# A change to a kernel

A Trainium2 kernel in raw Bass. Each change is traced through the code before it is run; then its result is given, and at the end why.

## The inputs

From the reference program:

~~~python
D_MODEL = 1024
BATCH = 1
SEQ = 512
DEPTH = 2
HEAD_DIM = 64
N_HEADS_A = D_MODEL // (2 * HEAD_DIM)
N_HEADS_B = D_MODEL // (2 * HEAD_DIM)
N_KV_B = N_HEADS_B // 4
N_HEADS_C = D_MODEL // HEAD_DIM
WINDOW_B = 128
DILATION_PAIRS = ((128, 1), (512, 4), (2048, 16))
BLOCK = 128
D_FF = 4 * D_MODEL
EPS = 1e-6
EVEN_IN_WIDTH = 3 * N_HEADS_A * HEAD_DIM + N_HEADS_B * HEAD_DIM + 2 * N_KV_B * HEAD_DIM
EVEN_MIX_WIDTH = (N_HEADS_A + N_HEADS_B) * HEAD_DIM
ODD_IN_WIDTH = 3 * N_HEADS_C * HEAD_DIM + N_HEADS_C
ODD_MIX_WIDTH = N_HEADS_C * HEAD_DIM
CHUNK = 64
MEM_LEN = 256
N_A_LAYERS = DEPTH // 2
N_B_LAYERS = DEPTH - N_A_LAYERS
MEM_HEADS = 4
MEM_HEAD_DIM = 64
MEM_W = MEM_HEADS * MEM_HEAD_DIM
MAIN_W = D_MODEL - MEM_W
CONV_W = MAIN_W
CONV_K = 3
DIFF_HEAD_DIM = 64
DIFF_HEADS = MAIN_W // (2 * DIFF_HEAD_DIM)
DIFF_QK = DIFF_HEADS * DIFF_HEAD_DIM
ROPE_DIM = DIFF_HEAD_DIM // 4
ROPE_THETA = 500000.0
D_FF_2 = 4 * D_MODEL
Q_BLOCK = 128
SUBLN_EPS = 1e-5
def setup_inputs(seed=0):
    out = dict(first_inputs(seed))
    for name, value in second_inputs(seed + 1).items():
        if name != "x":
            out[name + "_2"] = value
    return out
def setup_inputs(seed=0):
    import zlib
    import numpy as np
    out = dict(_drawn_inputs(seed))
    spreads = {}
    factors = {'g_mix': 4.006,
     'a_q_gain': 8.0,
     'a_k_gain': 8.0,
     'b_q_gain': 8.0,
     'b_k_gain': 8.0,
     'c_q_gain': 8.0,
     'c_k_gain': 8.0,
     'norm_mix_2': 4.42,
     'norm_mlp_2': 29.199,
     'b_q_norm_2': 200.0,
     'b_lam_2': 7.976,
     'b_subln_2': 200.0,
     'kv_norm_2': 200.0,
     'k_norm_2': 200.0,
     'mem_norm_2': 38.057,
     'mem_q_norm_2': 51.21,
     'mem_k_norm_2': 36.452,
     'b_sinks': 64.0}
    for name, (base, spread) in spreads.items():
        noise = np.random.default_rng([zlib.crc32(name.encode()), seed]).standard_normal(out[name].shape)
        drawn = base * np.exp(spread * noise) if base else spread * noise
        out[name] = __import__('jax').numpy.asarray(drawn.astype(out[name].dtype))
    for name, factor in factors.items():
        out[name] = (out[name] * factor).astype(out[name].dtype)
    return out
~~~

## The kernel

This version passes the check below. Parts that the changes do not touch are left out, as marked.

~~~python
import numpy as np
import concourse.bass as bass
from concourse import mybir
from contextlib import ExitStack
F32 = mybir.dt.float32
F32R = mybir.dt.float32r
BF16 = mybir.dt.bfloat16
ALU = mybir.AluOpType
ACT = mybir.ActivationFunctionType
AX = mybir.AxisListType
P = 128
D = 1024
SEQ = 512
MEM = 256
FF = 4096
KT = D // P
TB = SEQ // P
HD = 64
# ... lines 19 to 23 left out
RING = 8
# ... lines 25 to 27 left out
C_IDENT, C_MEAN, C_DELTA, C_LOGW, C_WIN, C_TRI, C_CAUSAL, C_CHUNK, C_COS, C_SIN = (
    0, 128, 256, 768, 1280, 1536, 2048, 2176, 2304, 2336)
C_ALL = 2368
# ... lines 31 to 33 left out
V_SUB = 98
# ... lines 35 to 68 left out
        self.heads = heads
# ... lines 70 to 72 left out
        self.scale = scale
# ... lines 74 to 82 left out
        self.forget = kw.get("forget", False)
        self.heads = kw.get("heads", [])
        self.diff = kw.get("diff", False)
# ... lines 86 to 88 left out
    def __init__(self, qs, ks, row, keys, v, tile=None, base=0, piece=None,
                 shared=None, bias=None, slope=0.0, mask=None, sink=None, forget=None):
        self.qs, self.ks = qs, ks
# ... lines 92 to 95 left out
        self.piece = piece
        self.bias, self.slope, self.mask, self.sink, self.forget = bias, slope, mask, sink, forget
        self.inverse = {}
        self.lo = [k[0] for k in keys]
        self.n = [P * (k[1] - k[0]) for k in keys]
        self.at_p = [sum(self.n[:i]) for i in range(TB)]
# ... lines 102 to 108 left out
def build(nc, w_all, w_f, x_t, mem_t, consts_d, vecs_d, out_t):
    ctx = ExitStack()
    with ctx:
        def sb(name, shape, dt=F32, where=ctx):
            return where.enter_context(nc.sbuf_tensor(name, shape, dt))
        def sem(name):
            return ctx.enter_context(nc.semaphore(name))
        xT = sb("xT", [P, KT, SEQ])
# ... lines 117 to 119 left out
        cst = sb("cst", [P, C_ALL])
# ... lines 121 to 124 left out
        norm_r = sb("norm_r", [P, 4, SEQ], F32R, only)
        only.close()
        rms_bc = sb("rms_bc", [P, SEQ])
        ssum = sb("ssum", [P, SEQ])
        sqb = sb("sqb", [P, 2, SEQ])
        wf_in = sb("wf_in", [P, P])
        wf_hi = sb("wf_hi", [P, P], F32R)
        wf_lo = sb("wf_lo", [P, P], F32R)
        c_hi = sb("c_hi", [16, SEQ], F32R)
        c_lo = sb("c_lo", [16, SEQ], F32R)
# ... lines 135 to 141 stand in the diff
        inv = sb("inv", [P, 32])
        newt = sb("newt", [P, 32])
        hsum = sb("hsum", [P, 32])
# ... lines 145 to 151 left out
        esink = sb("esink", [P, 16])
        nsink = sb("nsink", [P, 8])
        lam = sb("lam", [P, 8])
        h_hi = sb("h_hi", [P, KT, SEQ], F32R)
        h_lo = sb("h_lo", [P, KT, SEQ], F32R)
        only = ExitStack()
        hid_hi = sb("hid_hi", [P, HID, SEQ], F32R, only)
        hid_lo = sb("hid_lo", [P, HID, SEQ], F32R, only)
        relu = sb("relu", [P, 2, SEQ], F32, only)
        hsq = sb("hsq", [P, 2, SEQ], F32, only)
# ... lines 162 to 168 left out
        vN = arena[:, 8192:12288].rearrange("p (b n) -> p b n", b=TB)
        vD = arena[:, 8192:11264].rearrange("p (b n) -> p b n", b=TB)
        uP = arena[:, 8192:8192 + 6 * 514].rearrange("p (j n) -> p j n", j=6)
        rope_t = arena[:, 11264:12288].rearrange("p (k n) -> p k n", k=4)
        tn = arena[:, 12288:16384].rearrange("p (a b n) -> p a b n", a=2, b=TB)
# ... lines 174 to 179 stand in the diff
        mean_w = cst[:, C_MEAN:C_MEAN + P]
        s_in = [sem(f"s_in{i}") for i in range(6)]
        s_load = [sem(f"s_load{i}") for i in range(PAIRS)]
# ... lines 183 to 205 left out
        s_max = sem("s_max")
        s_prob = sem("s_prob")
        s_pn = sem("s_pn")
# ... lines 209 to 217 left out
        s_wf = sem("s_wf")
        s_fmm = sem("s_fmm")
# ... lines 220 to 225 stand in the diff
        s_clo = sem("s_clo")
        s_set = sem("s_set")
# ... lines 228 to 234 left out
        def v_to(first):
            return lambda b, w: vN[:, b, first:first + w]
        ATT = -(HD ** -0.5)
        stages = []
        stages.append(Stage("proj", norm="mem", mem=True, groups=[
            Group("N", heads=4, gains=((0, 4, f"mk{l}"),), qk=[mem_kT[:, l, c, :] for c in range(2)],
                  v=(lambda l: lambda b, w: mem_v[:, l, b, :])(l)) for l in range(2)]))
        stages.append(Stage("proj", norm="mix0", groups=[
            Group("N", heads=8, gains=((0, 8, "aq"),), qk=tiles(qT, 0, 4), scale=ATT),
            Group("N", heads=8, gains=((0, 8, "ak"),), qk=tiles(kT, 0, 4)),
            Group("N", heads=8, gains=((0, 8, "bq"),), qk=tiles(qT, 4, 4), scale=ATT),
# ... lines 246 to 252 left out
        def v_from(tensor, first, width=HD):
            return lambda j: tensor[:, j, first:first + width]
        heads = [Head([rows(qT, h // 2, HD * (h % 2))], [rows(kT, h // 2, HD * (h % 2))], HD * (h % 2), causal,
                      v_from(vN, HD * h), h // 2, HD * (h % 2), bias="dilated", slope=slopes[8 + h])
                 for h in range(8)]
        heads += [Head([rows(qT, 4 + h % 4, HD * (h // 4))], [rows(kT, 4, HD * (h // 4))], HD * (h // 4), near,
                       v_from(vN, 512 + HD * (h // 4)), 4 + h // 2, HD * (h % 2), bias="window",
                       slope=slopes[h], sink=h, shared=h // 4) for h in range(8)]
        stages.append(Stage("attn", heads=heads))
        stages.append(Stage("out"))
        stages.append(Stage("mlp", norm="mlp0"))
        stages.append(Stage("proj", norm="mix1", forget=True, groups=[
            Group("N", heads=8, gains=((0, 8, "cq"),), qk=tiles(qT, 0, 4), scale=ATT),
            Group("N", heads=8, gains=((0, 8, "cq"),), qk=tiles(qT, 4, 4), scale=ATT),
            Group("N", heads=8, gains=((0, 8, "ck"),), qk=tiles(kT, 0, 4)),
            Group("N", heads=8, gains=((0, 8, "ck"),), qk=tiles(kT, 4, 4)),
# ... lines 269 to 275 stand in the diff
            return [Head([rows(qT, 6 + h // 2, HD * (h % 2))],
                         [mem_kT[HD * (h % 2):HD * (h % 2) + HD, layer, h // 2, :]], HD * (h % 2), [(0, 2)] * TB,
                         (lambda l, h: lambda j: mem_v[:, l, j, HD * h:HD * h + HD])(layer, h),
                         6 + h // 2, HD * (h % 2)) for h in range(4)]
        c_t = [("c", j) for j in range(6)] + [("h", j) for j in range(6)] + [("b", j) for j in range(6)]
        stages.append(Stage("proj", norm="mixb0", rbc=True, groups=[
            Group("T", t=c_t[0:4]),
            Group("N", width=256, heads=4, gains=((0, 4, "mq0"),), qk=tiles(qT, 6, 2), scale=ATT),
            Group("T", t=c_t[4:8]), Group("T", t=c_t[8:12]),
            Group("T", t=c_t[12:16]), Group("T", width=256, t=c_t[16:18])]))
        stages.append(Stage("attn", heads=memory_heads(0), z=6))
        stages.append(Stage("out"))
        stages.append(Stage("mlp", norm="mlpb0"))
        stages.append(Stage("proj", norm="mixb1", groups=[
            Group("N", heads=8, gains=((0, 8, "dq"),), rope=8, qk=tiles(qT, 0, 4), scale=ATT),
            Group("N", heads=8, gains=((0, 4, "dq"), (4, 4, "mq1")), rope=4, qk=tiles(qT, 4, 4), scale=ATT)]))
        stages.append(Stage("proj", norm="kv", groups=[
            Group("N", heads=8, gains=((0, 8, "dk"),), rope=8, qk=tiles(kT, 0, 4)),
            Group("N", heads=4, gains=((0, 4, "dk"),), rope=4, qk=tiles(kT, 4, 2),
                  v=lambda b, w: vD[:, b, 0:w]),
            Group("N", v=lambda b, w: vD[:, b, 256:256 + w])]))
# ... lines 297 to 309 stand in the diff
        at = dict(tile=0, group=0, free=0, hin=0, sq=0, stat=0, var=0, bc=0, t=0, tra=0, trv=0, rn=0,
                  sm=0, unit=0, head=0, split=0, k2=0, pt=0, pta=0, ptv=0, hid=0, tr=0)
        carry = None
        x_free = 0
        for n, s in enumerate(stages):
# ... lines 315 to 326 left out
            if s.kind == "proj":
# ... lines 328 to 331 left out
                for g in s.groups:
# ... lines 333 to 339 left out
                    if g.heads:
                        if g is s.groups[-1]:
# ... lines 342 to 347 left out
                        at["tra"] += (len(g.qk) + 1) // 2
                        at["trv"] += len(g.qk) // 2
# ... lines 350 to 357 stand in the diff
                        at["ptv" if j % 2 else "pta"] += 1
                        h.copied.append((s_ptv, at["ptv"]) if j % 2 else (s_pta, at["pta"]))
                    h.splits = []
                    for m in range(len(h.qs)):
# ... lines 362 to 364 left out
                        same = bool(old) and h.shared is not None and old[1] == h.shared
                        at["k2"] += not same
                        h.splits.append(dict(copies=at["k2"], same=same, slot=s.slots[u % len(s.slots)], ready=at["split"],
                                             used=old[0] if old else None))
                        units.append((h.sm0 + (TB - 1) * len(h.qs) + m + 1, h.shared))
                    at["sm"] += TB * len(h.qs)
                    at["unit"] += TB
                    at["head"] += 1
                    if h.piece is None and h.base:
                        at["hin"] += 1
                        h.hin = at["hin"] + min(place + 2, s.z)
# ... lines 376 to 395 left out
        class Order:
            def __init__(self, eng, step):
                self.eng, self.step, self.n, self.last = eng, step, {}, None
            def do(self, ins, signal=None):
                self.last = signal or self.step
                ins.then_inc(self.last, 1)
                self.n[id(self.last)] = self.n.get(id(self.last), 0) + 1
            def mark(self):
                return self.last, self.n[id(self.last)]
            def sync(self):
                self.eng.wait_ge(self.last, self.n[id(self.last)])
# ... lines 407 to 475 left out
        def _(pe):
            mm = nc.tensor.matmul
            passes = ((0, 0), (0, 1), (1, 0))
            def bank(group, b):
                return ps[4 * (group % 2) + b]
            def wait_weights(n, i=None, d=0):
                pe.wait_ge(s_wlo, n + 1 if i is None else i * d + (n + 1))
            def group_mm(s, g, k, slot, part, first, last):
                w = (w_hi, w_lo)
                h = (hid_hi, hid_lo) if s.mem else (h_hi, h_lo)
                ins = None
                for b in range(g.blocks):
                    out = bank(g.grp, b)
                    for n, (a, m) in enumerate(passes):
                        st, en = first and n == 0, last and n == 2
                        if g.form == "T":
                            ins = mm(out[:, :], w[a][:, slot, part * 256 + b * P:part * 256 + b * P + P],
                                     h[m][:, k, :], start=st, stop=en)
                        else:
                            ins = mm(out[:, 0:g.width], h[a][:, k, b * P:(b + 1) * P],
                                     w[m][:, slot, part * 256:part * 256 + g.width], start=st, stop=en)
                return ins
            def stat_mm(s, to):
                ins = None
                for b in range(2 if s.mem else TB):
                    ins = mm(to[:, b:b + 1], ssum[:, b * P:(b + 1) * P], mean_w[:, 0:1], start=True, stop=True)
                ins.then_inc(s_stat, 1)
            def bc_mm(to):
                for b in range(TB):
                    ins = mm(to[:, b * P:(b + 1) * P], mean_w, rms_bc[:, b * P:(b + 1) * P],
                             start=True, stop=True)
                ins.then_inc(s_bc, 1)
            def transposes(g):
                pe.wait_ge(s_t, g.t0 + 1)
                pe.wait_ge(s_free, g.free0 + g.blocks)
                for c in range(len(g.qk)):
                    for b in range(g.blocks):
                        ins = nc.tensor.transpose(bank(g.grp, c)[:, b * P:(b + 1) * P],
                                                  tn[:, g.grp % 2, b, c * P:(c + 1) * P], ident)
                ins.then_inc(s_tr, 1)
            def proj(s):
                A = s.at
                other = s.groups[0].grp + 1
                for gi, g in enumerate(s.groups):
# ... lines 520 to 536 left out
                    for j in range(g.slots):
                        wait_weights(g.tile0 + j)
                        for part in range(parts):
# ... lines 540 to 542 left out
                            ins = group_mm(s, g, k, (g.tile0 + j) % RING, part, k == 0, k == KT - 1)
                        ins.then_inc(s_used, 1)
# ... lines 545 to 561 left out
                    if gi == 0 and s.forget:
                        pe.wait_ge(s_wf, 1)
                        for b in range(TB):
                            for k in range(KT):
                                for n, (a, m) in enumerate(passes):
                                    fm = mm(bank(other, 2)[:, b * 16:(b + 1) * 16],
# ... lines 568 to 574 left out
            def attention(s):
# ... lines 576 to 578 left out
                pe.wait_ge(s_trv, A["trv"])
                if s.heads[0].forget is not None:
                    pe.wait_ge(s_clo, 1)
# ... lines 582 to 591 stand in the diff
                    pe.wait_ge(s_qklo, d["ready"])
                    pe.wait_ge(s_k2, d["copies"])
# ... lines 594 to 606 stand in the diff
                    if h.idx > A["head"]:
                        before = s.heads[h.idx - A["head"] - 1]
                        if j < len(before.queries):
                            pe.wait_ge(*before.copied[j])
                    for n, i in enumerate(h.queries[j]):
                        a = h.at_p[i] + (j - h.lo[i]) * P
                        ins = nc.tensor.transpose(ps[3 + j][:, n * P:(n + 1) * P], prob[:, h.idx % 2, a:a + P], ident)
                    ins.then_inc(s_pt, 1)
                def free_output(h):
                    if h.idx > A["head"]:
                        before = s.heads[h.idx - A["head"] - 1]
                        if before.piece is not None:
                            pe.wait_ge(s_o, before.piece + 1)
                        else:
                            pe.wait_ge(s_hlo, before.hin)
                def piece_values(h):
# ... lines 623 to 625 left out
                    for i in range(TB):
                        for k in range(i + 1):
                            a = h.at_t[k] + (i - k) * P
                            ins = mm(ps[7][:, i * P:(i + 1) * P], probT[:, h.idx % 2, a:a + P], h.v(k),
                                     start=k == 0, stop=k == i)
                    ins.then_inc(s_pv, 1)
                def values(pair, j):
# ... lines 633 to 637 left out
                    if len(pair[0].queries[0]) == TB:
                        for h in pair:
                            q = h.queries[j]
                            t = probT[:, h.idx % 2, h.at_t[j]:h.at_t[j] + P * len(q)]
                            ins = mm(ps[7][h.base:h.base + HD, q[0] * P:SEQ], h.v(j), t, start=j == 0, stop=last)
                            if last:
                                ins.then_inc(s_pv, 1)
                    elif last:
                        for i in range(TB):
                            for k in range(pair[0].lo[i], i + 1):
                                for h in pair:
                                    a = h.at_t[k] + (i - k) * P
                                    ins = mm(ps[7][h.base:h.base + HD, i * P:(i + 1) * P], h.v(k),
                                             probT[:, h.idx % 2, a:a + P], start=k == h.lo[i], stop=k == i)
                                    if i == k == TB - 1:
                                        ins.then_inc(s_pv, 1)
                for n in range(len(s.heads) + 2):
                    new = s.heads[n] if n < len(s.heads) else None
                    mid = s.heads[n - 1] if 0 <= n - 1 < len(s.heads) else None
                    old = s.heads[n - 2] if n >= 2 else None
                    score = [(i, m) for i in range(TB) for m in range(len(new.qs))] if new else []
                    if old is None or (old.piece is None and not old.base):
                        value = []
                    elif old.piece is not None:
                        value = [lambda: piece_values(old)]
                    else:
# ... lines 664 to 669 stand in the diff
                                        (("s", 1), ("v", 1), ("s", 1), ("v", 1), ("s", 1), ("v", 9), ("t", 9), ("s", 9))):
                        for _ in range(count):
                            if what == "s" and score:
                                scores(new, *score.pop(0))
                            elif what == "v" and value:
# ... lines 675 to 680 stand in the diff
                pe.wait_ge(s_hlo, A["hin"])
                if s.prev.diff:
                    pe.wait_ge(s_y, 1)
                    for c in range(6):
                        if c >= 4:
                            pe.wait_ge(s_hlo, A["hin"] + c - 4 + 1)
                        for b in range(TB):
                            ins = nc.tensor.transpose(bank(g0 + 1, c % 4)[:, b * P:(b + 1) * P],
                                                      pieces[c // 2][:, b, (c % 2) * P:(c % 2) * P + P], ident)
                        ins.then_inc(s_tr, 1)
                for gi in range(2):
                    for j in range(KT):
                        n = A["tile"] + gi * 8 + j
                        wait_weights(n)
                        if s.prev.diff:
                            pe.wait_ge(s_hlo, A["hin"] + (min(j + 1, 6) if gi == 0 else 6))
                        for b in range(4):
                            for m, (a, c) in enumerate(passes):
                                ins = mm(bank(g0 + gi, b)[:, :], (w_hi, w_lo)[a][:, n % RING, b * P:(b + 1) * P],
                                         (h_hi, h_lo)[c][:, j, :], start=j == 0 and m == 0,
                                         stop=j == KT - 1 and m == 2)
                        ins.then_inc(s_used, 1)
            def mlp(s):
                A = s.at
                g0 = A["group"]
                with pe.Fori(0, HALVES) as i:
                    for gi in range(MLP_GROUPS):
                        up = gi < 4
                        base = 8 * gi if up else 32 + 16 * (gi - 4)
                        for j in range(8 if up else 16):
# ... lines 711 to 717 left out
                            src = (h_hi, h_lo) if up else (hid_hi, hid_lo)
                            for b in range(4):
# ... lines 720 to 723 left out
                                for m, (a, c) in enumerate(passes):
                                    ins = mm(bank(g0 + gi, b)[:, :], (w_hi, w_lo)[a][:, n % RING, b * P:(b + 1) * P],
                                             src[c][:, j, :], start=j == 0 and m == 0,
                                             stop=j == (7 if up else 15) and m == 2)
                            ins.then_inc(s_used, 1)
# ... lines 729 to 744 left out
        def _(act):
# ... lines 746 to 749 left out
            act.dma_start(cst[:], consts_d).then_inc(s_in[0], 16)
# ... lines 751 to 763 left out
            def norm_input(s, tiles):
# ... lines 765 to 770 left out
                for j in tiles:
                    if s.x_free:
                        act.wait_ge(s_free, s.x_free - KT + j + 1)
                    do(nc.scalar.activation(hi_lo(s)[0][:, j, 0:m], x[:, j, 0:m], ACT.Copy,
                                            scale=vec[:, g + j:g + j + 1]), s_hhi)
# ... lines 776 to 785 left out
            def transposed(g):
                for c in range(0, len(g.qk), 2):
                    act.wait_ge(s_tr, g.tr0 + 1)
                    do(nc.scalar.activation(g.qk[c], ps[4 * (g.grp % 2) + c][:, 0:P * g.blocks], ACT.Copy,
                                            scale=g.scale), s_tra)
            def proj(s):
# ... lines 792 to 809 left out
                for gi, g in enumerate(s.groups):
                    split_to(g.end + RING)
                    if not g.heads or (g is s.groups[-1]):
# ... lines 813 to 817 left out
                if s.forget:
                    act.wait_ge(s_cmm, 1)
                    do(nc.scalar.activation(c_hi[:], ps[4 * ((s.groups[5].grp + 1) % 2)][0:16, :], ACT.Copy), s_chi)
            def attention(s):
                A = s.at
                split_to(A["tile"] + RING)
                def exps(h, i):
                    unit = h.unit0 + i
                    for m in range(len(h.qs)):
                        sm = h.sm0 + i * len(h.qs) + m
                        col = slice(sm % 16, sm % 16 + 1)
                        act.wait_ge(s_max, sm + 1)
                        if m == 1:
                            dst = sqb[:, unit % 2, 0:h.n[i]]
                            if unit - 2 >= A["unit"]:
                                act.wait_ge(s_pn, unit - 1)
                        else:
                            dst = prob[:, h.idx % 2, h.at_p[i]:h.at_p[i] + h.n[i]]
                            if h.idx - 2 >= A["head"]:
                                old = s.heads[h.idx - 2 - A["head"]]
                                act.wait_ge(s_pt, old.pt0 + len(old.queries))
# ... lines 839 to 847 stand in the diff
                    for j in range(0, len(h.queries), 2):
                        act.wait_ge(s_pt, h.pt0 + j + 1)
                        w = P * len(h.queries[j])
                        do(nc.scalar.activation(probT[:, h.idx % 2, h.at_t[j]:h.at_t[j] + w], ps[3 + j][:, 0:w],
                                                ACT.Copy), s_pta)
                def output(h):
                    if h.piece is not None:
                        act.wait_ge(s_pv, h.idx + 1)
                        p = pieces[h.piece // 2][:, :, (h.piece % 2) * P:(h.piece % 2) * P + P]
                        do(nc.scalar.activation(p, ps[7][:, :].rearrange("p (b d) -> p b d", b=TB), ACT.Copy), s_o)
                    elif h.base:
                        act.wait_ge(s_pv, h.idx + 1)
                        do(nc.scalar.activation(h_hi[:, h.tile, :], ps[7][:, :], ACT.Copy), s_hhi)
                def split_hi(h):
                    for m, d in enumerate(h.splits):
                        q2, k2, _ = d["slot"]
                        own = slice(h.row, h.row + HD)
                        if d["used"]:
                            act.wait_ge(s_score, d["used"])
                        do(nc.scalar.activation(q2[own, :], h.qs[m], ACT.Copy), s_act if not d["same"] else s_qkhi)
                        if not d["same"]:
                            do(nc.scalar.activation(k2[own, 0:h.ks[m].shape[-1]], h.ks[m], ACT.Copy), s_qkhi)
                act.wait_ge(s_free, A["free"])
                act.wait_ge(s_used, A["tile"])
                act.wait_ge(s_trv, A["trv"])
# ... lines 873 to 878 stand in the diff
                        split_hi(s.heads[n + 1])
                    for i in range(3 if new else 0):
                        exps(new, i)
                    if n >= 2:
                        output(s.heads[n - 2])
                    if 0 <= n - 1 < len(s.heads):
# ... lines 885 to 890 stand in the diff
                            square(A["sq"] + k, pieces[k // 2][:, 2 * (k % 2):2 * (k % 2) + 2, :]
                                   .rearrange("p b n -> p (b n)"))
                    if s.diff and n == 9:
                        take_root(A["var"], 24)
                    if n < s.z:
                        act.wait_ge(s_used, A["tile"])
                        act.wait_ge(s_z, n + 1)
                        do(nc.scalar.activation(h_hi[:, n, :], qT[:, n, :], ACT.Copy), s_hhi)
            def out_proj(s):
                A = s.at
                split_to(A["tile"] + RING)
                if s.prev.diff:
                    for c in range(6):
                        act.wait_ge(s_tr, A["tr"] + c + 1)
                        do(nc.scalar.activation(h_hi[:, c, :], ps[4 * ((A["group"] + 1) % 2) + c % 4][:, :], ACT.Copy,
                                                scale=vec[:, V_SUB:V_SUB + 1]), s_hhi)
# ... lines 907 to 942 left out
        def _(dve):
            order = Order(dve, s_dve)
            do, sync = order.do, order.sync
            vt, vs, stt, tt = (nc.vector.tensor_tensor, nc.vector.tensor_scalar,
                               nc.vector.scalar_tensor_tensor, nc.vector.tensor_tensor)
            def norm_input(s, tiles):
                A = s.at
                x, m = source(s)
                hi, lo = hi_lo(s)
# ... lines 952 to 988 left out
            def forget_gates(s):
                bank = ps[4 * ((s.groups[0].grp + 1) % 2) + 2]
# ... lines 991 to 1000 left out
            def heads(s, g):
# ... lines 1002 to 1017 left out
                for b in range(nb):
                    bank = ps[4 * par + b]
# ... lines 1020 to 1053 left out
            def features(g):
                for n, (kind, j) in enumerate(g.t):
                    bank = ps[4 * (g.grp % 2) + n]
# ... lines 1057 to 1079 left out
            def proj(s):
# ... lines 1081 to 1106 left out
                if s.forget:
                    dve.wait_ge(s_chi, 1)
                    do(tt(c_lo[:], ps[4 * ((s.groups[5].grp + 1) % 2)][0:16, :], c_hi[:].bitcast(F32),
                          ALU.subtract), s_clo)
            def attention(s):
# ... lines 1112 to 1114 left out
                dve.wait_ge(s_used, A["tile"])
                sync()
                def row_min(h, i):
# ... lines 1118 to 1138 stand in the diff
                            do(tt(low, low, nsink[:, h.sink:h.sink + 1], ALU.min), s_max)
                def invert(h, i):
                    sm = h.sm0 + i * len(h.qs)
                    dve.wait_ge(s_prob, sm + len(h.qs))
                    c = [slice((sm + m) % 16, (sm + m) % 16 + 1) for m in range(len(h.qs))]
                    if h.sink is not None:
                        do(tt(den[:, c[0]], den[:, c[0]], esink[:, c[0]], ALU.add))
# ... lines 1146 to 1149 left out
                def normalise(h, i):
                    sm = h.sm0 + i * len(h.qs)
                    c = [slice((sm + m) % 16, (sm + m) % 16 + 1) for m in range(len(h.qs))]
                    p1 = prob[:, h.idx % 2, h.at_p[i]:h.at_p[i] + h.n[i]]
                    dve.wait_ge(*h.inverse[i])
                    if len(c) == 1:
                        do(vs(p1, p1, rden[:, c[0]], None, ALU.mult), s_pn)
                        return
                    do(tt(esink[:, c[1]], rden[:, c[1]], lam[:, 4:5], ALU.mult))
                    do(vs(p1, p1, rden[:, c[0]], None, ALU.mult))
                    sync()
                    do(stt(p1, sqb[:, (h.unit0 + i) % 2, 0:h.n[i]], esink[:, c[1]], p1, ALU.mult, ALU.add), s_pn)
                def copies(h):
                    if len(h.queries) > 1 and h.idx - 2 >= A["head"]:
                        dve.wait_ge(s_pv, h.idx - 1)
                    for j in range(1, len(h.queries), 2):
                        dve.wait_ge(s_pt, h.pt0 + j + 1)
                        w = P * len(h.queries[j])
                        do(nc.vector.tensor_copy(probT[:, h.idx % 2, h.at_t[j]:h.at_t[j] + w], ps[3 + j][:, 0:w]), s_ptv)
                def make_bias(h):
                    w, log = (512, C_LOGW) if h.bias == "dilated" else (256, C_WIN)
                    if h.idx - 2 >= A["head"]:
                        dve.wait_ge(s_max, h.sm0 - TB)
                    do(stt(bias_t[:, h.idx % 2, 0:w], cst[:, C_DELTA + 512 - w:C_DELTA + 512], h.slope,
                           cst[:, log:log + w], ALU.mult, ALU.add))
                def key_again(h):
                    for m, d in enumerate(h.splits):
                        if not d["same"]:
                            if d["used"]:
                                dve.wait_ge(s_score, d["used"])
                            do(nc.vector.tensor_copy(d["slot"][1][HD - h.row:2 * HD - h.row, 0:h.ks[m].shape[-1]],
                                                     h.ks[m]), s_k2)
                hin = [A["hin"]]
                def low_part(tile, src):
                    hin[0] += 1
# ... lines 1185 to 1197 stand in the diff
                    old = s.heads[n - 2] if n >= 2 else None
                    if new:
                        row_min(new, 0)
                    if mid:
                        invert(mid, 3)
                    if new:
                        row_min(new, 1)
                    if mid:
                        normalise(mid, 3)
                    if new:
                        invert(new, 0)
                        row_min(new, 2)
                        normalise(new, 0)
                        invert(new, 1)
                    if old and old.piece is None and old.base:
                        low_part(old.tile, ps[7][:, :])
                    if mid:
                        copies(mid)
                    if new:
                        normalise(new, 1)
# ... lines 1218 to 1224 stand in the diff
                    if s.diff and n == 8:
                        for k in range(6):
                            q = A["sq"] + k
                            dve.wait_ge(s_sq, q + 1)
                            do(nc.vector.tensor_reduce(hsum[:, 4 * k:4 * k + 4],
                                                       sqb[:, q % 2, :].rearrange("p (h d) -> p h d", d=P),
                                                       axis=AX.X, op=ALU.add), s_sqc)
                        sync()
                        do(vs(var[:, 0:24], hsum[:, 0:24], 1.0 / P, SUBLN_EPS, ALU.mult, ALU.add), s_var)
                    if s.diff and n == 9:
                        rsqrt(hsum[:, 0:24], A["var"], 24)
                        do(vs(newt[:, 0:24], hsum[:, 0:24], 1.0 - LAM_INIT, None, ALU.mult))
                        sync()
                        for k, piece in enumerate(pieces):
                            y = piece.rearrange("p b n -> p (b n)").rearrange("p (h d) -> p h d", d=P)
                            do(tt(y, y, newt[:, 8 * k:8 * k + 8].unsqueeze(2).to_broadcast([P, 8, P]), ALU.mult),
# ... lines 1241 to 1260 left out
            def mlp(s):
                A = s.at
                for half in range(HALVES):
# ... lines 1264 to 1269 left out
                    for u in range(4):
                        dve.wait_ge(s_used, t0 + 8 * (u + 1))
                        for b in range(4):
# ... lines 1273 to 1275 left out
                            do(stt(relu[:, t % 2], ps[4 * ((A["group"] + u) % 2) + b][:, :], 0.0, rms_bc[:],
                                   ALU.max, ALU.mult), s_free)
# ... lines 1278 to 1291 left out
            dve.wait_ge(s_in[0], 16)
            dve.wait_ge(s_in[1], 16)
# ... lines 1294 to 1300 stand in the diff
                a = V_LAM + 128 * n
                do(tt(fz[:, 0:64], vec[:, a:a + 64], vec[:, a + 64:a + 128], ALU.mult))
                sync()
                do(nc.vector.tensor_reduce(lam[:, n:n + 1], fz[:, 0:64], axis=AX.X, op=ALU.add), s_set if n else None)
                sync()
            for s in stages:
                if s.forget:
# ... lines 1308 to 1310 left out
                if s is stages[0]:
# ... lines 1312 to 1314 left out
                    do(vs(lam[:, 4:5], lam[:, 5:6], -LAM_INIT, None, ALU.add))
# ... lines 1316 to 1390 left out
~~~

## The check

Each version is built for the chip and then run in the instruction-level simulator with its race detector on. The run must end, and the outputs must be finite and agree with the reference within bounds. A version can fail by a data race, a semaphore race, a deadlock, NaN or inf, wrong values, a read of memory that it has not written, or a refusal by the build. The simulator fills memory that was never written with NaN and refuses most reads of bytes that still belong to an earlier tile.

## Change 1, to the kernel above

~~~diff
--- before.py
+++ after.py
@@ -135,7 +135,6 @@
         ident_r = sb("ident_r", [P, 16], F32R)
         ident_b = sb("ident_b", [P, P], BF16)
         causal_b = sb("causal_b", [P, P], BF16)
-        chunk_b = sb("chunk_b", [P, P], BF16)
         rn = sb("rn", [P, TB])
         var = sb("var", [P, 32])
         root = sb("root", [P, 32])
@@ -174,6 +173,8 @@
         prob = arena[:, 12288:14848].rearrange("p (a n) -> p a n", a=2)
         probT = arena[:, 14848:17408].rearrange("p (a n) -> p a n", a=2)
         bias_t = arena[:, 17408:18432].rearrange("p (a n) -> p a n", a=2)
+        bias_f = cst[:, C_DELTA:C_DELTA + 2 * SEQ].rearrange("p (a n) -> p a n", a=2)
+        bias_c = ssum
         pieces = [arena[:, a:a + 1024].rearrange("p (b n) -> p b n", b=TB) for a in (7168, 11264, 17408)]
         ps = [ctx.enter_context(nc.psum_tensor(f"ps{i}", [P, 512], F32)) for i in range(8)]
         ident = cst[:, C_IDENT:C_IDENT + P]
@@ -220,6 +221,8 @@
         s_fabs = sem("s_fabs")
         s_fln = sem("s_fln")
         s_flog = sem("s_flog")
+        s_fbc = sem("s_fbc")
+        s_fb = sem("s_fb")
         s_cmm = sem("s_cmm")
         s_z = sem("s_z")
         s_chi = sem("s_chi")
@@ -269,7 +272,7 @@
             Group("N", v=v_to(0)), Group("N", v=v_to(512))]))
         stages.append(Stage("attn", heads=[
             Head([rows(qT, h // 2, HD * (h % 2))], [rows(kT, h // 2, HD * (h % 2))], HD * (h % 2), causal,
-                 v_from(vN, HD * h), h // 2, HD * (h % 2), mask=causal_b, forget=h) for h in range(16)]))
+                 v_from(vN, HD * h), h // 2, HD * (h % 2), mask=causal_b, bias="forget", forget=h) for h in range(16)]))
         stages.append(Stage("out"))
         stages.append(Stage("mlp", norm="mlp1"))
         def memory_heads(layer):
@@ -297,13 +300,13 @@
         stages.append(Stage("attn", diff=True, heads=[
             Head([rows(qT, 3 * n + h // 2, HD * (h % 2)) for n in range(2)],
                  [rows(kT, 3 * n + h // 2, HD * (h % 2)) for n in range(2)], HD * (h % 2), causal,
-                 v_from(vD, P * h, P), piece=h, mask=chunk_b) for h in range(6)] + memory_heads(1)))
+                 v_from(vD, P * h, P), piece=h, bias="chunk") for h in range(6)] + memory_heads(1)))
         stages.append(Stage("out"))
         stages.append(Stage("mlp", norm="mlpb1", last=True))
         tiles_r = arena_r[:].rearrange("p a (b n) -> p (a b) n", b=2)
         for s in stages:
             if s.kind == "attn":
-                two = 13 if s.heads[0].bias else 34
+                two = 13 if s.heads[0].bias == "dilated" else 34
                 free = ([t[:, j, :] for j in range(6) for t in (h_hi, h_lo)] if s.diff else
                         [norm_r[:, j, :] for j in range(4)] + [tiles_r[:, two + j, :] for j in range(2)])
                 s.slots = [free[n:n + 3] for n in range(0, len(free), 3)]
@@ -350,8 +353,17 @@
                 assert not carry or stages[n + 1].kind == "proj"
             elif s.kind == "attn":
                 units = []
+                uses = []
+                def take(freed):
+                    uses.append(freed)
+                    k = len(uses) - 1
+                    return k % 3, uses[k - 3] if k >= 3 else None
                 for place, h in enumerate(s.heads):
                     h.sm0, h.unit0, h.idx, h.pt0 = at["sm"], at["unit"], at["head"], at["pt"]
+                    if h.bias == "forget":
+                        h.fb = place + 1
+                        h.fbank = take((s_fb, h.fb))
+                    h.bank = [take((s_max if h.bias else s_prob, h.sm0 + k + 1)) for k in range(TB * len(h.qs))]
                     h.copied = []
                     for j in range(len(h.queries)):
                         at["pt"] += 1
@@ -582,10 +594,11 @@
                 def scores(h, i, m):
                     sm = h.sm0 + i * len(h.qs) + m
                     n, first = h.n[i], h.lo[i] * P
-                    out = ps[sm % 3]
-                    if sm - 3 >= A["sm"]:
-                        pe.wait_ge(s_prob, sm - 3 + 1)
-                    plain = h.mask is None and h.forget is None
+                    at_bank, freed = h.bank[sm - h.sm0]
+                    out = ps[at_bank]
+                    if freed:
+                        pe.wait_ge(*freed)
+                    plain = h.mask is None
                     d = h.splits[m]
                     q2, k2, klo = d["slot"]
                     own = slice(h.row, h.row + HD)
@@ -594,13 +607,16 @@
                     mm(out[:, 0:n], q2[:, i * P:(i + 1) * P], k2[:, first:first + n], start=True, stop=False)
                     ins = mm(out[:, 0:n], q2[own, i * P:(i + 1) * P], klo[own, first:first + n],
                              start=False, stop=plain)
-                    if h.forget is not None:
-                        sel = ident_r[0:16, h.forget:h.forget + 1].to_broadcast([16, P])
-                        for c in (c_hi, c_lo):
-                            ins = mm(out[:, 0:n], sel, c[:, 0:n], start=False, stop=False)
                     if h.mask is not None:
                         ins = mm(out[:, n - P:n], ident_b[:], h.mask[:], start=False, stop=True)
                     ins.then_inc(s_score, 1)
+                def forget_bias(h):
+                    at_bank, freed = h.fbank
+                    if freed:
+                        pe.wait_ge(*freed)
+                    sel = ident_r[0:16, h.forget:h.forget + 1].to_broadcast([16, P])
+                    mm(ps[at_bank][:, :], sel, c_hi[:], start=True, stop=False)
+                    mm(ps[at_bank][:, :], sel, c_lo[:], start=False, stop=True).then_inc(s_fbc, 1)
                 def turn(h, j):
                     if j == 0:
                         pe.wait_ge(s_pn, h.unit0 + TB)
@@ -664,6 +680,8 @@
                         pair = (s.heads[n - 3], old)
                         value = [(lambda pair, j: lambda: values(pair, j))(pair, j) for j in range(len(old.queries))]
                     turns = list(range(len(mid.queries))) if mid else []
+                    if n == 0 and new.bias == "forget":
+                        forget_bias(new)
                     many = len(score) > TB
                     for what, count in ((("s", 3), ("v", 1), ("s", 1), ("v", 1), ("s", 1), ("v", 9), ("s", 1), ("t", 1),
                                          ("s", 1), ("t", 9), ("s", 9)) if many else
@@ -675,6 +693,8 @@
                                 value.pop(0)()
                             elif what == "t" and turns:
                                 turn(mid, turns.pop(0))
+                    if n + 1 < len(s.heads) and s.heads[n + 1].bias == "forget":
+                        forget_bias(s.heads[n + 1])
             def out_proj(s):
                 A = s.at
                 g0 = A["group"]
@@ -839,9 +859,14 @@
                         if h.sink is not None:
                             do(nc.scalar.activation(esink[:, col], nsink[:, h.sink:h.sink + 1],
                                                     ACT.Exp, scale=-1.0, bias=mneg[:, col]))
-                        src = dst if h.bias is not None else ps[sm % 3][:, 0:h.n[i]]
+                        src = dst if h.bias is not None else ps[h.bank[sm - h.sm0][0]][:, 0:h.n[i]]
                         do(nc.scalar.activation(dst, src, ACT.Exp, scale=-1.0, bias=mneg[:, col],
                                                 accum_out=den[:, col]), s_prob)
+                def forget_copy(h):
+                    act.wait_ge(s_fbc, h.fb)
+                    if h.fb > 2:
+                        act.wait_ge(s_max, h.sm0 - TB)
+                    do(nc.scalar.activation(bias_f[:, h.idx % 2], ps[h.fbank[0]][:, :], ACT.Copy), s_fb)
                 def copies(h):
                     if h.idx - 2 >= A["head"]:
                         act.wait_ge(s_pv, h.idx - 1)
@@ -873,6 +898,8 @@
                 act.wait_ge(s_sqc, A["sq"])
                 sync()
                 split_hi(s.heads[0])
+                if s.heads[0].bias == "forget":
+                    forget_copy(s.heads[0])
                 for n in range(len(s.heads) + 2):
                     new = s.heads[n] if n < len(s.heads) else None
                     if n + 1 < len(s.heads):
@@ -885,6 +912,8 @@
                         copies(s.heads[n - 1])
                     if new:
                         exps(new, 3)
+                    if n + 1 < len(s.heads) and s.heads[n + 1].bias == "forget":
+                        forget_copy(s.heads[n + 1])
                     if s.diff and n == 8:
                         act.wait_ge(s_pn, s.heads[6].unit0)
                         for k in range(6):
@@ -1118,21 +1147,31 @@
                     n = h.n[i]
                     bias = None
                     if h.bias:
-                        w = 512 if h.bias == "dilated" else 256
-                        bias = bias_t[:, h.idx % 2, w - (i + 1 - h.lo[i]) * P:w]
+                        w = 256 if h.bias == "window" else 512
+                        if h.bias == "forget":
+                            dve.wait_ge(s_fb, h.fb)
+                            bias = bias_f[:, h.idx % 2, 0:n]
+                        else:
+                            bias = (bias_c if h.bias == "chunk" else bias_t[:, h.idx % 2])[:, w - n:w]
                     for m in range(len(h.qs)):
                         sm = h.sm0 + i * len(h.qs) + m
                         low = mneg[:, sm % 16:sm % 16 + 1]
                         dve.wait_ge(s_score, sm + 1)
-                        src = ps[sm % 3][:, 0:n]
+                        src = ps[h.bank[sm - h.sm0][0]][:, 0:n]
                         if bias is None:
                             do(nc.vector.tensor_reduce(low, src, axis=AX.X, op=ALU.min), s_max)
                             continue
                         if h.idx - 2 >= A["head"]:
                             old = s.heads[h.idx - 2 - A["head"]]
                             dve.wait_ge(s_pt, old.pt0 + len(old.queries))
+                        dst = prob[:, h.idx % 2, h.at_p[i]:h.at_p[i] + n]
+                        if m == 1:
+                            unit = h.unit0 + i
+                            dst = sqb[:, unit % 2, 0:n]
+                            if unit - 2 >= A["unit"]:
+                                dve.wait_ge(s_pn, unit - 1)
                         do(nc.vector.tensor_tensor_reduce(
-                            out=prob[:, h.idx % 2, h.at_p[i]:h.at_p[i] + n], in0=src, in1=bias, scale=1.0, scalar=3e38,
+                            out=dst, in0=src, in1=bias, scale=1.0, scalar=3e38,
                             op0=ALU.add, op1=ALU.min, accum_out=low), None if h.sink is not None else s_max)
                         if h.sink is not None:
                             sync()
@@ -1185,13 +1224,17 @@
                     dve.wait_ge(s_hhi, hin[0])
                     do(tt(h_lo[:, tile, :], src, h_hi[:, tile, :].bitcast(F32), ALU.subtract), s_hlo)
                 key_again(s.heads[0])
-                if s.heads[0].bias:
+                if s.heads[0].bias == "dilated":
                     make_bias(s.heads[0])
+                    sync()
+                if s.diff:
+                    do(nc.vector.memset(bias_c[:, 0:SEQ - P], 0.0))
+                    do(nc.vector.tensor_copy(bias_c[:, SEQ - P:SEQ], cst[:, C_CHUNK:C_CHUNK + P]))
                     sync()
                 for n in range(len(s.heads) + 2):
                     new = s.heads[n] if n < len(s.heads) else None
                     mid = s.heads[n - 1] if 0 <= n - 1 < len(s.heads) else None
-                    if n and new and new.bias:
+                    if n and new and new.bias in ("dilated", "window"):
                         sync()
                     if n + 1 < len(s.heads):
                         key_again(s.heads[n + 1])
@@ -1218,7 +1261,7 @@
                         invert(new, 2)
                         row_min(new, 3)
                         normalise(new, 2)
-                        if n + 1 < len(s.heads) and new.bias:
+                        if n + 1 < len(s.heads) and new.bias in ("dilated", "window"):
                             make_bias(s.heads[n + 1])
                     if n < s.z:
                         low_part(n, qT[:, n, :])
@@ -1294,7 +1337,6 @@
             dve.wait_ge(s_in[5], 16)
             do(nc.vector.tensor_copy(ident_b[:], ident))
             do(nc.vector.tensor_copy(causal_b[:], cst[:, C_CAUSAL:C_CAUSAL + P]))
-            do(nc.vector.tensor_copy(chunk_b[:], cst[:, C_CHUNK:C_CHUNK + P]))
             do(nc.vector.tensor_copy(ident_r[:], cst[:, 0:16]))
             do(vs(nsink[:], vec[:, V_SINK:V_SINK + 8], -1.0, None, ALU.mult), s_set)
             for n in range(2):
~~~

### Trace

1. The diff, hunk by hunk:
 - `chunk_b` goes (256 bytes per partition).
 - `bias_f` is a two-slot view of `cst` columns 256..1280. `bias_c` names `ssum`.
 - New semaphores `s_fbc`, `s_fb`.
 - Forget heads gain `bias="forget"` and keep their mask. The six diff heads swap their mask for `bias="chunk"`.
 - The slot choice `two` tests for `"dilated"`.
 - `take` rotates PSUM banks 0..2 and records each use's releasing semaphore.
 - PE: `scores` uses `h.bank`. `forget_bias` makes a bank of broadcast c, before the loop body at n=0 and then at the end of each trip.
 - ACT: `forget_copy` moves that bank to `bias_f`. `exps` uses the new bank index.
 - DVE: `row_min` gets bias sources, a second destination in `sqb` for m=1, and a wait on `s_pn`. There is a memset and copy into `bias_c`, and `make_bias` is restricted. The `chunk_b` fill is removed.

2. Does `bias_f` destroy constants still needed? Columns 256..1280 are `C_DELTA` and `C_LOGW`. The printed reader is `make_bias`, used by dilated and window heads, all in the first attention stage. The first forget copy comes a whole stage later, behind `s_free`, `s_used` and `s_trv`. Identity (0..128), mean (128..256), window (1280) and causal (2048) columns are untouched. No printed later reader is harmed.

3. Bank rotation in the forget stage. Uses per head are one bias and four scores. Head 0: bias k=0, scores k=1..4. Head 1: bias k=5, scores k=6..9. PE issues the same order: `forget_bias(new)` at n=0, four scores, then `forget_bias(s.heads[n + 1])` after the trip. Use 3 waits for use 0, which is `(s_fb, 1)`. Use 5 takes bank 2 after use 2, released by `s_max` at head 0's second score. Use 8 takes bank 2 after `(s_fb, 2)`. With a bias, the score bank is read by DVE's reduce only, because ACT then takes `src = dst`. `s_max` is therefore the right release. For memory heads ACT reads PSUM, and `s_prob` is used. The last head, place 15, has bias k=75 in bank 0 and waits for k=72. The table matches.

4. Can the forget stage stall? ACT's `forget_copy(s.heads[0])` waits `s_fbc` >= 1, and PE issues that before its first score. For head 1, ACT copies after `exps(new, 3)`. PE supplies the bias after trip 0, whose turns are empty. DVE's `row_min` of head 1 waits `s_fb` >= 2, with all of head 0's `row_min` calls already issued. In trip 1, PE issues three scores, then the turns. The turns need `s_pn` for head 0, and DVE supplies it after `row_min(new, 1)`, which needs only two scores. This stage drains.

5. Is a `bias_f` slot overwritten early? Head 2 (fb=3) waits `s_max` >= `h.sm0 - TB`, the count after all four of head 0's reductions, and head 0 used the same parity. Heads 0 and 1 have no previous user. Closed by `act.wait_ge(s_max, h.sm0 - TB)`.

6. Values for forget. The old passes added c over 0:n, and `bias_f[:, h.idx % 2, 0:n]` covers the same keys. The group of c_hi (`start=True, stop=False`) and c_lo (`stop=True`) is the only open one in its bank. The Trainium skill's PSUM page allows one VectorE tensor input from PSUM; here `src` is PSUM and `bias` is SBUF. Legal.

7. Values for chunk. `bias_c` is zero in 0:384 and the chunk tile in 384:512. For i=0, n=128, the slice is 384:512; for i=3, n=512, it is 0:512. The tile lands on the last 128 columns, where the mask matmul put it. With the mask gone, `plain` is true and the klo matmul carries `stop=True`. DVE writes `bias_c` and calls `sync()` before its first read. Whether an earlier PE read of `ssum` in `stat_mm` is ordered by a DVE wait lies in left-out proj lines. Nothing here decides it.

8. The new destination for m=1. Lines added in `row_min`:
 `dst = sqb[:, unit % 2, 0:n]`
 `if unit - 2 >= A["unit"]:`
 `dve.wait_ge(s_pn, unit - 1)`
 Who increments `s_pn`? Among the printed lines only DVE's `normalise` does, once per unit: through `vs(...)` for one score set, through `stt(...)` for two. PE confirms the count: `pe.wait_ge(s_pn, h.unit0 + TB)` stands for all four rows of a head. So `s_pn` >= unit-1 means that units up to unit-2 are normalised. Those normalise calls sit on the same DVE stream as the wait. Are they earlier in it?

9. Let U = `A["unit"]` at the diff stage, with `s_pn` = U on entry, since every earlier unit was normalised. Trip n=0, new = head 0, mid absent. The DVE order printed is:
 - `row_min(new, 0)`: unit U, U-2 < U, no wait.
 - `row_min(new, 1)`: unit U+1, no wait.
 - `invert(new, 0)`: needs `s_prob` for unit U's two score sets. ACT supplies it, as both mins are out.
 - `row_min(new, 2)`: m=0 goes to `prob`. For m=1, unit = U+2, the test is U >= U, so DVE waits for `s_pn` >= U+1.
 - `normalise(new, 0)`: the instruction that would raise `s_pn` to U+1. It comes after `row_min(new, 2)`.
 The wait needs an increment from a later instruction of the same in-order queue.

10. Could another path satisfy it? The ACT version of this wait, in `exps` for m=1, has the same value U+1 but sits on ACT, so DVE could pass `row_min(new, 2)` and reach `normalise(new, 0)`. That explains why the order worked when the min wrote nothing to `sqb`. Now DVE holds the wait itself. `s_pn` cannot carry a surplus: `normalise` signals once per unit and `at["unit"]` counts TB per head. Are the calls perhaps reordered by a scheduler? This is raw Bass with explicit waits and nothing reorders them. `Order.do` only attaches the increment. The stall stands.

11. Consequences: ACT finishes `exps` for units U and U+1 and waits for `s_max` for unit U+2's second set. PE can send later scores only until their banks must be released by `s_max`. No engine raises `s_pn`. Even with head 0 passed, head 1's `row_min(new, 1)` would wait for `normalise(mid, 3)`, printed just below it, so the fault is structural.

12. Remaining places. Heads without a second score set never reach the added wait, so the dilated, window and forget stages are unaffected. `sqb` is [P, 2, SEQ], and n <= 512 fits. `two` still gives 13 for the first stage and 34 for forget, diff and memory, as before. SBUF shrinks. In-place exps on `sqb` follow DVE's write through `s_max`.

13. Weighing: the forget bank and copy protocol closes through `s_fb`, `s_max` and `s_fbc`, and the chunk values are right. The unseen `ssum` ordering is only a possible fault. The self-wait in `row_min(new, 2)` of the first diff head is certain on every schedule, because the wait precedes its only producer on one queue. The forecast is a deadlock in the diff attention stage.

Verdict before the run: it deadlocks (chance of passing: 2 in 100).

### Result

The version deadlocked.

~~~text
DeadlockException: Deadlock detected!
simulate(): machine quiescent with 17 timeline(s) still parked — deadlock:
  core 0 I-14783: parked on SemWait { wait: SyncWait { sync_type: semaphore, id: 133, ant_name: Some("s_max"), wait_mode: sem_ge_imm, wait_value: Some(150), wait_reg: None }, receive_overhead_ns: 4 }
  core 0 I-18983: parked on SemWait { wait: SyncWait { sync_type: semaphore, id: 135, ant_name: Some("s_pn"), wait_mode: sem_ge_imm, wait_value: Some(145), wait_reg: None }, receive_overhead_ns: 7 }
  core 0 I-19782: parked on SemWait { wait: SyncWait { sync_type: semaphore, id: 111, ant_name: Some("s_wlo"), wait_mode: sem_ge_reg, wait_value: None, wait_reg: Some("SP_tmp_86") }, receive_overhead_ns: 0 }
[cut]
~~~

## Trying a fix

Steps 8 to 10 found it. The `s_pn` value 145 is U+1 with U = 144; `s_max` 150 is the unwritten minimum of sm 149. The repair here places `normalise(new, 0)` before `row_min(new, 2)`, and likewise `normalise(mid, 3)` before `row_min(new, 1)`, the slip in step 11.

~~~diff
--- before.py
+++ after.py
@@ -1244,12 +1244,11 @@
                     if mid:
                         invert(mid, 3)
-                    if new:
-                        row_min(new, 1)
                     if mid:
                         normalise(mid, 3)
                     if new:
+                        row_min(new, 1)
                         invert(new, 0)
+                        normalise(new, 0)
                         row_min(new, 2)
-                        normalise(new, 0)
                         invert(new, 1)
                     if old and old.piece is None and old.base:
~~~

Each `row_min` now follows the `normalise` call two units back, so all four added waits have an earlier producer. The moved calls wait only for inverses issued before them, and `invert` already stood ahead of both delayed minima, so no new cross-engine dependency arises. The writes to `sqb` stay guarded. The remaining risk is what the deadlock hid. Chance of passing: 84 in 100.

The patched version passed the check.

The run ended, so none of the added waits stalls in the new order, and it shows that the `ssum` risk of step 7, a guess at left-out lines, did not show; the patched version was not run on a chip. It cures the fault and keeps the whole change. It gives up issuing two minima ahead of the `normalise` calls, in all attention stages; a test on `len(new.qs)` could confine that to the diff heads. Neither swap was tested alone.

## Why change 1 failed

A wait placed on an in-order engine can be met only by calls already issued there when that engine is the sole source of the count. The order of DVE calls is in the code, and the Trainium skill's PSUM page gives VectorE a strict FIFO queue. Before the change the guard on `sqb` stood on ACT alone, and the minimum of a second score set wrote nothing there. A chip would hang too (not run).

The trace in hindsight. The forecast was right, by the right cause. Steps 8 to 10 decided it, and step 11's further claim recounts: in head 1, unit 149 would wait for 148, which `normalise(mid, 3)` raised only afterwards. The patch swaps that pair too.

Step 7 left open whether an earlier PE read of `ssum` is ordered before the `bias_c` write, since those lines are left out. The patched version keeps `bias_c = ssum` and passed, so the checker found no race there. The bank rotation and the copy protocol of steps 3 to 6 also stand unchanged in it; only the place of two minima among the DVE calls differs.

To carry over. When a change makes an earlier instruction on an engine write a rotating buffer that a later one on the same engine releases, lay out that engine's call order and check that each wait value is already raised by calls before it. If it is not, either the release has to be called first or that number of buffers is too small for the order.
